# A change to a kernel

A Trainium2 kernel in Tile for eight cores. Each change is traced through the code before it is run; then its result is given, and at the end why.

## The inputs

From the reference program:

~~~python
D_MODEL = 2048
BATCH = 1
SEQ = 256
DEPTH = 2
N_MIXERS = 2
N_CONV_LAYERS = (DEPTH + 1) // 2
N_SB_LAYERS = DEPTH // 2
N_HEADS = 16
HEAD_DIM = D_MODEL // N_HEADS
CONV_WIDTH = 31
FFN_CONV_WIDTH = 3
D_FF = 5632
BLOCK_Q = 128
RMS_EPS = 1e-6
LN_EPS = 1e-5
kernel_name = "hybrid_conformer_stickbreaking_convffn_adaln"
_drawn_inputs = setup_float32
def setup_float32(seed: int = 0) -> dict:
    key = jax.random.key(0)
    ks = jax.random.split(key, 24)
    D, F = D_MODEL, D_FF
    nrm = jax.random.normal
    f32 = jnp.float32
    return {
        'x': nrm(ks[0], (BATCH, SEQ, D), f32),
        'c': nrm(ks[1], (BATCH, D), f32),
        'mix_norm_g': 1.0 + 0.01 * nrm(ks[2], (DEPTH, D), f32),
        'mix_mod_w': nrm(ks[3], (DEPTH, D, 3 * D), f32) * (0.5 * D ** -0.5),
        'mix_mod_b': 0.01 * nrm(ks[4], (DEPTH, 3 * D), f32),
        'cv_pw1_w': nrm(ks[5], (N_CONV_LAYERS, D, 2 * D), f32) * D ** -0.5,
        'cv_pw1_b': 0.01 * nrm(ks[6], (N_CONV_LAYERS, 2 * D), f32),
        'cv_dw_w': nrm(ks[7], (N_CONV_LAYERS, CONV_WIDTH, D), f32) * CONV_WIDTH ** -0.5,
        'cv_dw_b': 0.01 * nrm(ks[8], (N_CONV_LAYERS, D), f32),
        'cv_ln_g': 1.0 + 0.01 * nrm(ks[9], (N_CONV_LAYERS, D), f32),
        'cv_ln_b': 0.01 * nrm(ks[10], (N_CONV_LAYERS, D), f32),
        'cv_pw2_w': nrm(ks[11], (N_CONV_LAYERS, D, D), f32) * D ** -0.5,
        'cv_pw2_b': 0.01 * nrm(ks[12], (N_CONV_LAYERS, D), f32),
        'sb_qkv_w': nrm(ks[13], (N_SB_LAYERS, D, 3 * D), f32) * D ** -0.5,
        'sb_o_w': nrm(ks[14], (N_SB_LAYERS, D, D), f32) * D ** -0.5,
        'ffn_norm_g': 1.0 + 0.01 * nrm(ks[15], (DEPTH, D), f32),
        'ffn_mod_w': nrm(ks[16], (DEPTH, D, 3 * D), f32) * (0.5 * D ** -0.5),
        'ffn_mod_b': 0.01 * nrm(ks[17], (DEPTH, 3 * D), f32),
        'ffn_up_w': nrm(ks[18], (DEPTH, D, 2 * F), f32) * D ** -0.5,
        'ffn_dw_w': nrm(ks[19], (DEPTH, FFN_CONV_WIDTH, 2 * F), f32) * FFN_CONV_WIDTH ** -0.5,
        'ffn_dw_b': 0.01 * nrm(ks[20], (DEPTH, 2 * F), f32),
        'ffn_down_w': nrm(ks[21], (DEPTH, F, D), f32) * F ** -0.5,
        'final_norm_g': 1.0 + 0.01 * nrm(ks[22], (D,), f32),
    }
def setup_float32(seed=0):
    import zlib
    import numpy as np
    out = dict(_drawn_inputs(seed))
    spreads = {}
    factors = {'mix_norm_g': 8.0,
     'mix_mod_b': 5.209,
     'cv_pw1_b': 8.0,
     'cv_dw_b': 8.0,
     'cv_ln_g': 8.0,
     'cv_ln_b': 21.606,
     'cv_pw2_b': 8.0,
     'ffn_norm_g': 8.0,
     'ffn_mod_b': 5.09,
     'ffn_dw_b': 8.0,
     'final_norm_g': 32.481}
    for name, (base, spread) in spreads.items():
        noise = np.random.default_rng([zlib.crc32(name.encode()), seed]).standard_normal(out[name].shape)
        drawn = base * np.exp(spread * noise) if base else spread * noise
        out[name] = __import__('jax').numpy.asarray(drawn.astype(out[name].dtype))
    for name, factor in factors.items():
        out[name] = (out[name] * factor).astype(out[name].dtype)
    return out
def setup_inputs():
    return {k: jnp.asarray(v).astype(jnp.bfloat16) for k, v in setup_float32(0).items()}
~~~

## The kernel

This version passes the check below. Parts that the changes do not touch are left out, as marked.

~~~python
import math
import ml_dtypes
import numpy as np
from concourse import bass, mybir
BF = mybir.dt.bfloat16
F32 = mybir.dt.float32
AF = mybir.ActivationFunctionType
OP = mybir.AluOpType
AX = mybir.AxisListType
ALL = [list(range(8))]
D = 2048
RMS_EPS = 1e-6
LN_EPS = 1e-5
SCALE = 1.0 / math.sqrt(128.0)
ZW = 262
W1 = 32
WINDOW = 900_000
def input_shard_spec():
    m = ("core_a", "core_b", "hbm")
    return {
        "x": (None, None, m),
        "mix_norm_g": (None, m),
# ... lines 23 to 46 left out
class Kernel:
    def __init__(self, tc, nc, ins, out, cp, wp, ap, tp, pp):
        self.tc, self.nc, self.ins, self.out = tc, nc, ins, out
        self.cp, self.wp, self.ap, self.tp, self.pp = cp, wp, ap, tp, pp
        self.mid = None
        self.hold = 0
        self.wd, self.wbytes, self.wlast = [], 0, None
        self.window = WINDOW
    def mm(self):
        return self.pp.tile([128, 512], F32, name="mm", tag="mm", bufs=4)
    def cv(self):
        return self.pp.tile([128, 512], F32, name="cv", tag="cv", bufs=2)
    def ms(self):
        return self.pp.tile([128, 512], F32, name="ms", tag="ms", bufs=2)
    def junk(self, n):
        p = self.cv()
        for _ in range(n):
            self.nc.tensor.matmul(p[:, 0:128], self.eyeb, self.eyeb, start=True, stop=True)
    def wdma(self, dst, src):
        ins = self.nc.sync.dma_start(out=dst, in_=src).ins
        size = 2
        for d in dst.shape:
# ... lines 69 to 72 left out
        if self.wlast is not None:
            self.tc.add_manual_dep(
# ... lines 75 to 79 left out
        self.wd.append((ins, self.wbytes))
    def load_k(self, t, w, step=4, between=None):
        w = w.rearrange("(k p) c -> p k c", p=128)
        for k in range(0, 16, step):
            self.wdma(t[:, k : k + step, :], w[:, k : k + step, :])
            if between:
                between()
    def load_cols(self, w, col=None, between=None):
        t = self.wp.tile([128, 16, 256], BF, name="w8", tag="w8", bufs=7)
        self.load_k(t, w if col is None else w[:, bass.ds(col, 256)], between=between)
        return t
    def run(self):
        nc, ins = self.nc, self.ins
        self.setup()
        evs = []
        evs = [self.ap.tile([128, 8, ZW // 2], F32, name=f"evz{h}") for h in range(2)]
        self.evz = [evs, evs]
        self.evv = [self.ap.tile([128, 8, 256], BF, name=f"evv{h}") for h in range(2)]
        self.evr = self.evv
        self.evs = [self.ap.tile([128, 8, 3], F32, name=f"evs{h}") for h in range(2)]
        self.evf = [self.ap.tile([128, 8, 1 + h // 2], F32, name=f"evf{h}") for h in range(3)]
        self.evd = self.ap.tile([128, 8, 2], F32, name="evd")
        shared = [t[:] for t in (*evs, *self.evv, *self.evs, *self.evf, self.evd)]
        with self.tc.collective(replica_groups=ALL, shared_outs=shared, sems=34) as cc:
            self.cc = cc
            self.nsem = 0
            self.warm = self.ap.tile([128, 2], F32, name="warm")
            nc.vector.memset(self.warm[:], 0.0)
            self.gather(self.evd, self.warm[:])
            self.body()
    def gather(self, dst, src, a2a=False, cols=None):
        dst = dst if cols is None else dst[:, :, 0:cols]
        s = self.cc.sems[self.nsem]
        self.nsem += 1
        if a2a:
            inc = self.cc.remote_dma_broadcast_einops(dst[:], src, remote_sem=s, rearrange="R p S f -> S p R f")
        else:
            inc = self.cc.remote_dma_broadcast_einops(dst[:], src, remote_sem=s, repeat="R p f -> S p R f")
        self.cc.wait_inc(s, inc, acquire=[dst[:]])
    def setup(self):
        nc, ins, cp = self.nc, self.ins, self.cp
        nc.scalar.preload_act_table_set("silu_and_others")
        S1 = cp.tile([16, 128], BF, name="S1")
        nc.sync.dma_start(out=S1[:], in_=ins["c"][0].rearrange("(k p) -> k p", p=128))
        self.pid = nc.sync.partition_id()
        gpid = nc.gpsimd.partition_id()
        eye = np.eye(128, dtype=np.float32)
# ... lines 127 to 129 left out
        cstb = cp.tile([128, 3, 128], BF, name="cst_sb")
        a = nc.scalar
        a.dma_start(out=cstb[:], in_=cst[:].rearrange("p (a b) -> p a b", a=3))
        self.x_in = cp.tile([128, 2, 256], BF, name="x_in")
        a.dma_start(out=self.x_in[:], in_=ins["x"][0].rearrange("(h p) c -> p h c", p=128))
        G1 = cp.tile([10, 256], BF, name="G1")
        G2 = cp.tile([31, 256], BF, name="G2")
        G3 = cp.tile([13, 256], BF, name="G3")
        S3 = self.ap.tile([8, 2, 704], BF, name="S3", tag="rsend", bufs=2)
        g = nc.gpsimd
        mb = lambda n, p: ins[n].rearrange("l (j c) -> l j c", c=2048)[:, :, bass.ds(p * 256, 256)]
        a.dma_start(out=G2[:, :], in_=ins["cv_dw_w"][0])
        a.dma_start(out=G1[8:10, :], in_=ins["mix_norm_g"][:, :])
        g.dma_start(out=G1[0:6, :], in_=mb("mix_mod_b", gpid))
        g.dma_start(out=G1[6:8, :], in_=ins["cv_pw1_b"][0].rearrange("(j c) -> j c", c=2048)[:, bass.ds(gpid * 256, 256)])
        gv = lambda n: ins[n].rearrange("r (g c) -> r g c", g=2)[:, :, bass.ds(gpid * 704, 704)]
        g.dma_start(
            out=S3[0:6, :, :],
# ... lines 148 to 150 left out
        self.comb = cp.tile([8, 2, 64], BF, name="comb")
# ... lines 152 to 155 left out
        self.pw1 = [self.load_cols(w, self.pid * 256)]
        q = nc.sync
        small = [(G3[0:6, :], mb("ffn_mod_b", self.pid)), (G3[6:8, :], ins["ffn_norm_g"][:, :])]
        small += [(G3[8:9, :], ins["final_norm_g"][:].rearrange("(a c) -> a c", a=1))]
        small += [(G3[9 + i : 10 + i, :], ins[n][:, :]) for i, n in enumerate(("cv_dw_b", "cv_ln_g", "cv_ln_b", "cv_pw2_b"))]
        def one():
            if small:
                dst, src = small.pop(0)
                q.dma_start(out=dst, in_=src)
        self.pw1.append(self.load_cols(w, self.pid * 256 + 2048, between=one))
        self.load_mod(0, (2,), between=one)
        self.load_mod(1, (1, 0))
        self.pw2 = self.load_cols(ins["cv_pw2_w"][0])
        self.eyeb, self.neg = cstb[:, 0, :], cstb[:, 2, :]
        self.sc = cp.tile([128, 16], BF, name="sc")
        p = self.pp.tile([128, 128], BF, name="trp", tag="ms", bufs=2)
        nc.tensor.transpose(p[:, 0:16], S1[:], self.eyeb[0:16, 0:16])
        nc.scalar.activation(self.sc[:], p[:, 0:16], AF.Silu)
        f = cp.tile([128, 2, 128], F32, name="cst_f")
        nc.vector.tensor_copy(f[:], cstb[:, 0:2, :])
        self.eye, self.tri = f[:, 0, :], f[:, 1, :]
        self.oneb = cp.tile([128, 1], BF, name="oneb")
        nc.vector.memset(self.oneb[:], 1.0)
        self.ones = cp.tile([128, 128], F32, name="ones")
        nc.vector.memset(self.ones[:], 1.0)
        self.dn = [self.wp.tile([128, 6, 1024], BF, name=f"dn{q}") for q in range(2)]
        self.act = self.ap.tile([128, 6, 256], BF, name="act")
        for t in (*self.dn, self.act):
            nc.gpsimd.memset(t[64:128, 5, :], 0.0)
        self.xs = cp.tile([128, 2, 256], F32, name="xs")
        for h in range(2):
            p = self.pp.tile([128, 256], BF, name="trp", tag="ms", bufs=2)
# ... lines 188 to 190 left out
        self.V1 = cp.tile([128, 2, 10], F32, name="V1")
        self.V2 = cp.tile([128, 2, 31], F32, name="V2")
        self.V = cp.tile([128, 2, 13], F32, name="V")
        self.V3 = cp.tile([128, 11, 8], F32, name="V3")
        self.rows(G2, 31, self.V2, 0.5)
        self.dg31 = cp.tile([128, 62, 128], BF, name="dg31", tag="big")
# ... lines 197 to 199 left out
        self.wsum = cp.tile([128, 2, 11], F32, name="wsum")
    def rows(self, G, n, V, scale):
        p = self.pp.tile([128, 2, 64], BF, name="trp", tag="ms", bufs=2)
        for t in range(2):
            self.nc.tensor.transpose(p[:, t, 0:n], G[:, t * 128 : t * 128 + 128], self.eyeb[0:n, 0:n])
        self.nc.vector.tensor_scalar(out=V[:], in0=p[:, :, 0:n], scalar1=scale, scalar2=None, op0=OP.mult)
    def diag(self, out, col, e):
        if e == 0:
            self.nc.vector.tensor_scalar(out=out, in0=self.eyeb, scalar1=col, scalar2=None, op0=OP.mult)
        elif e == 1:
            self.nc.scalar.activation(out, self.eyeb, AF.Copy, scale=col)
        else:
            self.nc.gpsimd.tensor_scalar(out=out, in0=self.eyeb, scalar1=col, scalar2=None, op0=OP.mult)
    def make_dg31(self, lo, hi, engines):
        for n, i in enumerate(range(lo, hi)):
            self.diag(self.dg31[:, i, :], self.V2[:, i // 31, i % 31 : i % 31 + 1], engines[n % len(engines)])
    def load_v3(self):
# ... lines 217 to 219 left out
        p = self.pp.tile([128, 11, 8], BF, name="trp", tag="ms", bufs=2)
# ... lines 221 to 230 left out
    def dg3_jobs(self, l, dg):
        return dg, [
            lambda i=i, m=m, k=k: self.diag(
                dg[:, i, k, :], self.V3[:, m, l * 3 + k : l * 3 + k + 1], 1 if k == 1 else 0
            )
            for i, m in ((0, 0), (1, 2), (5, 10), (2, 4), (3, 6), (4, 8))
            for k in range(3)
        ]
    def load_mod(self, s, parts, between=None):
        w = self.ins["mix_mod_w" if s % 2 == 0 else "ffn_mod_w"][s // 2]
        for j in parts:
            self.mod_w[s, j] = self.load_cols(w, self.pid * 256 + 2048 * j, between)
    def mod(self, s, parts):
        nc = self.nc
# ... lines 245 to 257 left out
        V, b0 = (self.V1, 3 * (s // 2)) if s % 2 == 0 else (self.V, 3 * (s // 2))
        lo, hi = min(parts), max(parts) + 1
        m = self.cp.tile([128, 6], F32, name=f"mod{s}_{lo}")
        nc.vector.tensor_tensor(
            out=m[:, lo * 2 : hi * 2].rearrange("p (j t) -> p j t", t=2),
            in0=p[:, lo * 2 * W1 : hi * 2 * W1].rearrange("p (j t w) -> p j t w", t=2, w=W1)[:, :, :, 0],
            in1=V[:, :, b0 + lo : b0 + hi].rearrange("p t j -> p j t"),
            op=OP.add,
        )
        return m
    def mod_A(self, s, m):
        g = self.V1[:, :, 8 + s // 2] if s % 2 == 0 else self.V[:, :, 6 + s // 2]
        A = self.cp.tile([128, 2], F32, name=f"A{s}")
        self.nc.vector.scalar_tensor_tensor(
            out=A[:], in0=m[:, 2:4], scalar=1.0, in1=g, op0=OP.add, op1=OP.mult
        )
        return A
    def z_sq(self, h, dve=False):
        xs = self.xs[:, :, h * 128 : h * 128 + 128]
        sq = self.tp.tile([128, 2, 128], BF, name="sq")
        if dve:
            self.nc.vector.tensor_tensor(out=sq[:], in0=xs, in1=xs, op=OP.mult)
            return sq
        for t in range(2):
            self.nc.scalar.activation(sq[:, t, :], xs[:, t, :], AF.Square)
        return sq
    def z_ss(self, sq, p=None):
        p = self.ms() if p is None else p
        for t in range(2):
            self.nc.tensor.matmul(p[:, 0:1], sq[:, t, :], self.oneb[:], start=t == 0, stop=t == 1)
        return p
    def send_z(self, s, h, m, A, p=None, dve=False):
        nc = self.nc
        payf = self.ap.tile([128, ZW // 2], F32, name="pay", tag="pay", bufs=2)
# ... lines 292 to 302 left out
        def rest():
            if p is None:
                self.put_ss(payf, self.z_ss(sq))
            self.gather(self.evz[s % 2][h], payf[:])
        return rest
    def send_parts(self, s, h, m, A, mg, dve=False):
        nc = self.nc
        payf = self.ap.tile([128, ZW // 2], F32, name="pay", tag="pay", bufs=2)
        pv = payf[:].bitcast(BF)[:, 0:260].rearrange("p (t f) -> p t f", t=2)
        ev = self.evz[s % 2][h]
        nc.gpsimd.tensor_copy(pv[:, :, 128:130], m[:, 0:2].unsqueeze(2).to_broadcast([128, 2, 2]))
        ga = self.tp.tile([128, 2], F32, name="ga")
        nc.vector.tensor_tensor(out=ga[:], in0=mg[:, 4:6], in1=A[:], op=OP.mult)
        xa = []
        for t in range(2):
            xa.append(self.tp.tile([128, 128], F32, name="cy", bufs=10))
# ... lines 319 to 326 left out
        def square():
            sq.append(self.z_sq(h, dve))
        def part(t, p):
            nc.vector.scalar_tensor_tensor(
                out=pv[:, t, 0:128], in0=p[:, 0:128], scalar=ga[:, t : t + 1], in1=xa[t][:], op0=OP.mult, op1=OP.add
            )
            self.gather(ev[:, :, t * 65 : t * 65 + 65], payf[:, t * 65 : t * 65 + 65])
        def rest():
            self.put_ss(payf, self.z_ss(sq[0]))
            self.gather(ev[:, :, 130:131], payf[:, 130:131])
        return part, square, rest
    def put_ss(self, payf, p):
        self.nc.vector.tensor_scalar(
            out=payf[:, 130:131], in0=p[:, 0:1], scalar1=1.0 / D, scalar2=RMS_EPS / 8, op0=OP.mult, op1=OP.add
        )
    def do_mid(self):
        if self.hold:
            self.hold -= 1
            return
        f, self.mid = self.mid, None
        if f:
            f()
    def rsqrt(self, x, side=None):
        v = self.nc.vector
        y = self.tp.tile([128, 3], F32, name="rsy")
        t = self.tp.tile([128, 2], F32, name="rst")
        xh = self.tp.tile([128, 1], F32, name="rsx")
# ... lines 354 to 370 left out
    def rsqrt_ln(self, x):
        y = self.tp.tile([128, 2], F32, name="rsl")
        self.nc.scalar.activation(y[:, 0:1], x[:], AF.Ln)
        self.nc.scalar.activation(y[:, 1:2], y[:, 0:1], AF.Exp, scale=-0.5)
        return y[:, 1:2]
    def rstd_a(self, s, h, ln=False):
        ss = self.tp.tile([128, 1], F32, name="ss")
        self.nc.vector.tensor_reduce(out=ss[:], in_=self.evz[s % 2][h][:, :, 130], axis=AX.X, op=OP.add)
        return self.rsqrt_ln(ss) if ln else self.rsqrt(ss)
    def rstd_b(self, y):
        nc = self.nc
        p = self.ms()
        nc.tensor.matmul(p[:, 0:128], y.to_broadcast([128, 128]), self.eye, start=True, stop=True)
        r = self.ap.tile([128, 128], F32, name="rbc", tag="rbc", bufs=3)
        nc.scalar.copy(r[:], p[:, 0:128])
        return r
    def proj(self, s, h, lhs):
        p = self.mm()
        n = 129 if h == 0 else 128
        ev = self.evz[s % 2][h][:].bitcast(BF)
        for k in range(16):
            t, r = divmod(k, 8)
            self.nc.tensor.matmul(p[:, 0:n], lhs(2 * r + t), ev[:, r, t * 130 : t * 130 + n], start=k == 0, stop=k == 15)
        return p
    def body(self):
        pss = [self.z_ss(self.z_sq(h), self.cv()) for h in range(2)]
        m0 = self.mod(0, (1, 0))
        A0 = self.mod_A(0, m0)
        for h in range(2):
            self.send_z(0, h, m0, A0, pss[h])()
        self.junk(30)
        self.make_dg31(33, 62, (0, 0, 1))
        self.conformer()
        self.ffn(0)
        self.attention()
        self.ffn(1)
    def load_pw1(self):
        w = self.ins["cv_pw1_w"][0]
        self.pw1 = [self.load_cols(w, self.pid * 256 + 2048 * j) for j in range(2)]
    def conformer(self):
# ... lines 411 to 419 left out
        gp = self.ap.tile([128, 2, 286], BF, name="gp")
        nc.vector.memset(gp[:, :, 0:30], 0.0)
        self.bias1 = self.cp.tile([128, 4], F32, name="bias_pw1")
        self.hb1 = self.cp.tile([128, 2], F32, name="hb_pw1")
        self.cvb = self.ap.tile([128, 2, 2, 128], F32, name="cvb", tag="cvq")
        tile = lambda h, j, t: self.proj(0, h, lambda k: self.pw1[j][:, k, t * 128 : t * 128 + 128])
        y = self.rstd_a(0, 0)
        pv = [tile(0, 0, 0), tile(0, 0, 1)]
# ... lines 428 to 437 left out
        self.dg0, dg0 = self.dg3_jobs(0, self.cp.tile([128, 6, 3, 128], BF, name="dg3_0"))
# ... lines 439 to 448 left out
        def ln(h):
            lns[h] = self.ln_a(h)
        self.conv_tile(1, 0, gp, lambda: ln(0))
        self.ln_b(0, *lns[0])
        msc = self.mod(1, (1,))
        A1 = self.mod_A(1, msc)
        m1 = self.mod(1, (0,))
        gb = self.tp.tile([128, 2], F32, name="gb")
# ... lines 457 to 463 left out
        part, square, rest = self.send_parts(1, 0, m1, A1, mg)
        self.colproj(self.pw2, 0, mg, lambda: self.conv_stats(1), part)
        square()
        self.junk(14)
# ... lines 468 to 471 left out
        def second():
            self.colproj(self.pw2, 1, mg)
            self.mid = self.send_z(1, 1, m1, A1, dve=True)
        self.second = [(1, lambda: self.ln_b(1, *lns[1])), (6, second)]
    def glu_val(self, h, t, pv, r):
        nc = self.nc
        bv = self.bias1[:, t : t + 1]
        if h == 0:
            nc.vector.tensor_tensor(out=bv, in0=pv[:, 128:129], in1=self.V1[:, t, 6:7], op=OP.add)
        vt = self.tp.tile([128, 128], F32, name="vt", bufs=4)
        nc.vector.tensor_tensor(out=vt[:], in0=pv[:, 0:128], in1=r[:], op=OP.mult)
        nc.scalar.activation(vt[:], vt[:], AF.Identity, bias=bv)
        return vt
    def glu_gate(self, h, t, pg, r, vt, gp):
# ... lines 486 to 491 left out
        gt = self.tp.tile([128, 128], F32, name="gt", bufs=2)
# ... lines 493 to 497 left out
    def conv_tile(self, h, t, gp, mid=None):
# ... lines 499 to 510 left out
        if t == 0:
            self.vb = self.tp.tile([128, 2, 2, 128], BF, name="cvsb", bufs=2)
# ... lines 513 to 516 left out
    def conv_stats(self, h):
        nc = self.nc
        p = self.ms()
        for i in range(2):
            for t in range(2):
                nc.tensor.matmul(p[:, i : i + 1], self.vb[:, i, t, :], self.oneb[:], start=t == 0, stop=t == 1)
        st = self.tp.tile([128, 3], F32, name="lnst")
        nc.vector.tensor_scalar(out=st[:, 0:2], in0=p[:, 0:2], scalar1=1.0 / D, scalar2=None, op0=OP.mult)
        nc.vector.tensor_scalar(out=st[:, 2:3], in0=p[:, 0:1], scalar1=-1.0 / D, scalar2=None, op0=OP.mult)
        self.gather(self.evs[h], st[:])
    def ln_a(self, h):
        nc = self.nc
        v = self.cvb[:, h]
        st = self.tp.tile([128, 5], F32, name="lnr")
        nc.vector.tensor_reduce(out=st[:, 0:3], in_=self.evs[h][:].rearrange("p r c -> p c r"), axis=AX.X, op=OP.add)
        p = self.ms()
        bc = lambda i: p[:, i * 128 : i * 128 + 128].unsqueeze(1).to_broadcast([128, 2, 128])
        nc.tensor.matmul(p[:, 0:128], st[:, 0:1].to_broadcast([128, 128]), self.eye, start=True, stop=True)
        nc.vector.scalar_tensor_tensor(
            out=st[:, 3:4], in0=st[:, 0:1], scalar=st[:, 2:3], in1=st[:, 1:2], op0=OP.mult, op1=OP.add
        )
        nc.vector.tensor_scalar(out=st[:, 4:5], in0=st[:, 3:4], scalar1=0.0, scalar2=LN_EPS, op0=OP.max, op1=OP.add)
        rs = self.rsqrt(st[:, 4:5], lambda: nc.vector.tensor_tensor(out=v, in0=v, in1=bc(0), op=OP.subtract))
        return p, rs
    def ln_b(self, h, p, rs):
        nc = self.nc
        v = self.cvb[:, h]
        nc.tensor.matmul(p[:, 128:256], rs.to_broadcast([128, 128]), self.eye, start=True, stop=True)
        pay = self.ap.tile([128, 2, 128], BF, name="payv", tag="payv", bufs=2)
        for t in range(2):
            nc.vector.scalar_tensor_tensor(
                out=v[:, t, :], in0=v[:, t, :], scalar=self.V[:, t, 10:11], in1=p[:, 128:256], op0=OP.mult, op1=OP.mult
            )
            nc.scalar.activation(pay[:, t, :], v[:, t, :], AF.Silu, bias=self.V[:, t, 11:12])
            self.gather(self.evv[h][:, :, t * 128 : t * 128 + 128], pay[:, t, :])
    def colproj(self, w, h, mg, between=None, after=None):
        nc = self.nc
        for t in range(2):
            p = self.mm()
            for k in range(16):
                tt, r = divmod(k, 8)
                if t == 0 and k == 12 and between:
                    between()
                nc.tensor.matmul(
                    p[:, 0:128],
# ... lines 562 to 572 left out
    def load_up(self, l):
        w = self.ins["ffn_up_w"][l]
        self.up = [self.wp.tile([128, 16, n], BF, name=f"up{q}", tag=f"up{q}") for q, n in enumerate((768, 640))]
        for q, parts in enumerate((((0, 320), (5888, 448)), ((320, 384), (5632, 256)))):
            o = 0
            for c0, n in parts:
                self.load_k(self.up[q][:, :, o : o + n], w[:, bass.ds(self.pid * 704 + c0, n)], 4 if n < 320 else 2)
                o += n
    def load_down(self, l):
        w = self.ins["ffn_down_w"][l]
        self.window = WINDOW + 600_000
        for q in range(2):
            t = self.dn[q]
            for c in range(0, 1024, 512):
                cs = slice(q * 1024 + c, q * 1024 + c + 512)
                ts = slice(c, c + 512)
                self.wdma(t[:, 0:2, ts], w[0:256, cs].rearrange("(k p) c -> p k c", p=128))
                self.wdma(t[:, 2:5, ts], w[320:704, cs].rearrange("(k p) c -> p k c", p=128))
                self.wdma(t[0:64, 5, ts], w[256:320, cs])
        self.window = WINDOW
    def ffn(self, l):
        nc = self.nc
        s = 2 * l + 1
        up, dn, act = self.up, self.dn, self.act
        if l == 0:
            self.load_up(1)
            self.load_mod(3, (2,))
        u = self.big[:, 0 : 11 * 258].rearrange("p (m c) -> p m c", m=11)
        if l == 0:
            self.dg1, dg1 = self.dg3_jobs(
                1, self.big[:, 3072 : 3072 + 18 * 128].rearrange("p (i k c) -> p i k c", i=6, k=3)
            )
        dg = self.dg1 if l else self.dg0
        C = self.ap.tile([128, 11], F32, name="C", tag="C")
        S = self.ap.tile([128, 11], F32, name="S", tag="S")
# ... lines 608 to 624 left out
        def on_pe(m, h):
            return m % 2 == 0 and m not in ((0, 2) if h else (4, 6))
        def conv_a(m, h):
            y = self.tp.tile([128, 128], F32, name="cy", bufs=10)
            ys[m, h] = y
            if not on_pe(m, h):
                nc.scalar.activation(
                    y[:],
                    u[:, m, h * 128 : h * 128 + 128],
                    AF.Identity,
                    scale=self.V3[:, m, l * 3 : l * 3 + 1],
                    bias=C[:, m : m + 1],
                )
            return y
# ... lines 639 to 656 left out
        def conv_c(m, h):
            hs = slice(h * 128, h * 128 + 128)
            if m == 10:
                y, p = ys.pop((m, h)), ys.pop(("p", h))
                nc.vector.scalar_tensor_tensor(
                    out=act[0:64, 5, hs],
                    in0=p[64:128, 0:128],
                    scalar=C[64:128, m : m + 1],
# ... lines 665 to 667 left out
                )
            elif (m ^ 1, h) in done:
                a, b = ys.pop((m, h)), ys.pop((m ^ 1, h))
                nc.vector.tensor_tensor(out=act[:, m // 2, hs], in0=a[:], in1=b[:], op=OP.mult)
            done.add((m, h))
        done = set()
        wait, pa, pb, pc = [], [], [], []
        def ups(h, ms):
            out = []
            for m in ms:
                def job(m=m):
                    q, c = where[m]
                    p = self.proj(s, h, lambda k: up[q][:, k, c : c + 128])
                    self.do_mid()
                    wait.append((m, h, p))
                    if h in rb:
                        ev()
                out.append(job)
            return out
        def ev():
            while wait:
                m, h, p = wait.pop(0)
                evac(m, h, p)
                step()
                pa.append((m, h, conv_a(m, h)))
        def step(lag=2):
            while pc:
                conv_c(*pc.pop(0))
            while len(pa) > lag:
                j = pa.pop(0)
                conv_b(*j)
                pc.append(j[:2])
        def flush():
            step(0)
            while pc:
                conv_c(*pc.pop(0))
        def ra(h):
            st["y", h] = self.rstd_a(s, h, l == 1 and h == 0)
        def rbj(h):
            rb[h] = self.rstd_b(st["y", h])
            ev()
        def down(h):
            send = []
            def job(M):
                if not send:
                    send.append(self.ap.tile([128, 8, 256], BF, name="rsend", tag="rsend", bufs=2))
                p = self.mm()
                for i, k in enumerate((0, 1, 5, 2, 3, 4)):
                    nc.tensor.matmul(
                        p[:, 0:128],
                        dn[M // 8][:, k, (M % 8) * 128 : (M % 8) * 128 + 128],
                        act[:, k, h * 128 : h * 128 + 128],
                        start=i == 0,
                        stop=i == 5,
# ... lines 722 to 729 left out
                if M == 15:
                    self.gather(self.evr[h], send[0][:], a2a=True)
            return [lambda M=M: job(M) for M in range(16)]
        def down_q(q):
            send = []
            def job(r):
                if not send:
                    send.append(self.ap.tile([128, 8, 128], BF, name="rsendq", tag="rsend", bufs=2))
                p = self.mm()
                for t in range(2):
                    M = r * 2 + t
                    for i, k in enumerate((0, 1, 5, 2, 3, 4)):
                        nc.tensor.matmul(
                            p[:, t * 64 : t * 64 + 64],
                            dn[M // 8][:, k, (M % 8) * 128 : (M % 8) * 128 + 128],
                            act[:, k, 128 + q * 64 : 192 + q * 64],
                            start=i == 0,
                            stop=i == 5,
# ... lines 748 to 753 left out
                if r == 7:
                    self.gather(self.evr[1][:, :, q * 128 : q * 128 + 128], send[0][:], a2a=True)
            return [lambda r=r: job(r) for r in range(8)]
        def resid_q(q):
            p = self.ms()
            for r in range(8):
                nc.tensor.matmul(
                    p[:, 0:128], self.eyeb, self.evr[1][:, r, q * 128 : q * 128 + 128], start=r == 0, stop=r == 7
                )
            for t in range(2):
                x = self.xs[:, t, 128 + q * 64 : 192 + q * 64]
                nc.vector.scalar_tensor_tensor(
                    out=x,
                    in0=p[:, t * 64 : t * 64 + 64],
                    scalar=st["g"][:, 4 + t : 5 + t],
                    in1=x,
                    op0=OP.mult,
                    op1=OP.add,
                )
        st = {}
        def gate():
            st["g"] = self.mod(s, (2,))
        def resid(h):
            p = self.ms()
            for r in range(8):
                nc.tensor.matmul(p[:, 0:256], self.eyeb, self.evr[h][:, r, :], start=r == 0, stop=r == 7)
            add(h, p)
        def add(h, p):
            for t in range(2):
                x = self.xs[:, t, h * 128 : h * 128 + 128]
                nc.vector.scalar_tensor_tensor(
                    out=x,
                    in0=p[:, t * 128 : t * 128 + 128],
                    scalar=st["g"][:, 4 + t : 5 + t],
                    in1=x,
                    op0=OP.mult,
                    op1=OP.add,
                )
        A, B = (5, 7, 9, 0, 2, 10), (4, 6, 8, 1, 3)
        A0, B0 = (0, 2, 10, 5, 7, 9), (4, 6, 8, 1, 3)
        a0 = ups(0, A0)
        b0 = ups(0, B0)
        jobs = [a0[0], lambda: ra(0), a0[1], lambda: rbj(0)] + a0[2:]
        jobs[3], jobs[4] = jobs[4], jobs[3]
        for i, f in reversed(self.second):
            jobs.insert(i, f)
        u1 = ups(1, A)
        jobs += b0[:2] + [lambda: ra(1), b0[2], u1[0], u1[1], lambda: rbj(1)] + u1[2:] + b0[3:] + ups(1, B)
        d0 = down(0)
        jobs += [d0.pop(0), flush]
        d0.append(lambda: nc.scalar.preload_act_table_set("natural_log_exp_and_others"))
        if l == 0:
            def mods2():
                self.m2 = self.mod(2, (1, 0))
                self.A2 = self.mod_A(2, self.m2)
            def gate2():
                self.mg2 = self.mod(2, (2,))
            def mods3():
                self.m3 = self.mod(3, (1, 0))
                self.A3 = self.mod_A(3, self.m3)
            def res(h):
                resid(h)
                self.mid = self.send_z(2, h, self.m2, self.A2)
            d1 = down(1)
            jobs += d0 + [gate, mods2, gate2] + d1[:4] + [lambda: res(0)] + d1[4:]
            for i, j in enumerate(jobs):
                j()
                if i > 20 and dg1:
                    dg1.pop(0)()
            self.load_down(1)
            self.second = lambda: res(1)
            self.mods3 = mods3
        else:
            def res0():
                resid(0)
                self.mid = self.send_final(0)
                self.hold = 1
            def fin_y():
                st["y0"] = self.final_a(0)
                for t in range(2):
                    self.diag(self.dgate[:, t, :], st["g"][:, 4 + t : 5 + t], t)
            d2, d3 = down_q(0), down_q(1)
            jobs += d0 + [gate] + d2 + [res0] + d3[:6] + [fin_y, lambda: resid_q(0), lambda: self.final_b(0, st["y0"], 0, 1, 0)] + d3[6:]
            for j in jobs:
                j()
            self.outq = self.cp.tile([128, 2, 8, 256], BF, name="outq", tag="big")
            y0 = st["y0"]
            self.final_b(0, y0, 1, 2, 0)
            self.junk(10)
            rest = self.send_quarter(0)
            self.final_b(0, y0, 2, 3, 1)
            self.final_b(0, y0, 3, 4, 0)
            rest()
            self.junk(5)
            y2 = self.last_quarter()
            self.quarter_out(0, y2)
            self.quarter_out(1, self.final_c())
    def attention(self):
        nc = self.nc
        T = self.ap.tile([128, 6, 256], BF, name="qkvT", tag="cvq")
        vtok = self.ap.tile([128, 2, 2, 128], BF, name="vtok")
        bias = self.cp.tile([128, 6], F32, name="bias_qkv")
        st = {}
        def tile(h, m):
            w = self.qkv[m // 2]
            p = self.proj(2, h, lambda k: w[:, k, (m % 2) * 128 : (m % 2) * 128 + 128])
            self.do_mid()
            return p
        def evac(h, m, p):
            if h == 0:
                nc.scalar.copy(bias[:, m : m + 1], p[:, 128:129])
            tmp = self.tp.tile([128, 128], F32, name="qt")
            nc.vector.tensor_tensor(out=tmp[:], in0=p[:, 0:128], in1=st["r", h][:], op=OP.mult)
            nc.scalar.activation(T[:, m, h * 128 : h * 128 + 128], tmp[:], AF.Identity, bias=bias[:, m : m + 1])
        def vtr(h):
            p = self.pp.tile([128, 256], BF, name="trp", tag="ms", bufs=2)
            for hd in range(2):
                nc.tensor.transpose(p[:, hd * 128 : hd * 128 + 128], T[:, 4 + hd, h * 128 : h * 128 + 128], self.eyeb)
            nc.vector.tensor_copy(vtok[:, h, :, :], p[:].rearrange("p (a b) -> p a b", a=2))
        def score(h):
            nb = h + 1
            n = nb * 256
            zp = self.mm()
            for b in range(nb):
                for hd in range(2):
                    c = (b * 2 + hd) * 128
                    nc.tensor.matmul(
                        zp[:, c : c + 128],
                        T[:, 2 + hd, b * 128 : b * 128 + 128],
                        T[:, hd, h * 128 : h * 128 + 128],
                        start=True,
                        stop=True,
                    )
            ze = self.ap.tile([128, 2, 512], F32, name="ze", tag="rsend", bufs=2)
            z, e = ze[:, 0, :], ze[:, 1, :]
            d = slice(h * 256, h * 256 + 256)
            nc.vector.scalar_tensor_tensor(
                out=z[:, d].rearrange("p (a b) -> p a b", a=2),
                in0=zp[:, d].rearrange("p (a b) -> p a b", a=2),
                scalar=SCALE,
                in1=self.neg.unsqueeze(1).to_broadcast([128, 2, 128]),
                op0=OP.mult,
                op1=OP.add,
            )
            if h == 1:
                nc.vector.tensor_scalar(out=z[:, 0:256], in0=zp[:, 0:256], scalar1=SCALE, scalar2=None, op0=OP.mult)
            for b in reversed(range(nb)):
                d = slice(b * 256, b * 256 + 256)
                nc.scalar.activation(e[:, d], z[:, d], AF.Abs)
                nc.scalar.activation(e[:, d], e[:, d], AF.Exp, scale=-1.0)
                nc.scalar.activation(e[:, d], e[:, d], AF.Ln, bias=1.0)
            st["ze", h] = z, e
        def softplus(h):
            z, e = st["ze", h]
            for b in reversed(range(h + 1)):
                d = slice(b * 256, b * 256 + 256)
                nc.vector.scalar_tensor_tensor(
                    out=e[:, d], in0=z[:, d], scalar=0.0, in1=e[:, d], op0=OP.max, op1=OP.add
                )
        def stick(h):
            nb = h + 1
            z, sp = st["ze", h]
            a = self.tp.tile([128, 512], BF, name="a", bufs=2)
            for b in reversed(range(nb)):
                d = slice(b * 256, b * 256 + 256)
                sps = self.mm() if b == nb - 1 else self.cv()
                nc.tensor.matmul(sps[:, 0:256], self.tri, sp[:, d], start=True, stop=b == nb - 1)
                if b < nb - 1:
                    nc.tensor.matmul(sps[:, 0:256], self.ones[:], sp[:, 256:512], start=False, stop=True)
                nc.vector.tensor_tensor(out=z[:, d], in0=z[:, d], in1=sps[:, 0:256], op=OP.subtract)
                nc.scalar.activation(a[:, d], z[:, d], AF.Exp)
            st["a", h] = a
        def mix(h):
            nb = h + 1
            a = st["a", h]
            op = self.cv()
            for hd in range(2):
                for b in range(nb):
# ... lines 932 to 935 left out
            pay = self.ap.tile([128, 256], BF, name="payv", tag="payv", bufs=2)
            nc.vector.tensor_copy(pay[:], op[:, 0:256])
            self.gather(self.evv[h], pay[:])
        y = self.rstd_a(2, 0, True)
        ps = [tile(0, 0), tile(0, 1)]
        st["r", 0] = self.rstd_b(y)
        for m in range(2):
            evac(0, m, ps[m])
        for m in range(2, 4):
            evac(0, m, tile(0, m))
        self.second()
        evac(0, 4, tile(0, 4))
        score(0)
        p5 = tile(0, 5)
        softplus(0)
        evac(0, 5, p5)
        self.mods3()
        stick(0)
        vtr(0)
        y = self.rstd_a(2, 1, True)
        ps = [tile(1, 0)]
        mix(0)
        ps.append(tile(1, 1))
        st["r", 1] = self.rstd_b(y)
        evac(1, 0, ps[0])
        evac(1, 1, ps[1])
        for m in range(2, 4):
            evac(1, m, tile(1, m))
        part, square, self.mid = self.send_parts(3, 0, self.m3, self.A3, self.mg2, dve=True)
        self.colproj(self.ow, 0, self.mg2, lambda: score(1), part)
        square()
        evac(1, 4, tile(1, 4))
        p5 = tile(1, 5)
        softplus(1)
        evac(1, 5, p5)
        stick(1)
        def end():
            vtr(1)
            mix(1)
            nc.scalar.preload_act_table_set("silu_and_others")
        def second():
            self.colproj(self.ow, 1, self.mg2)
            self.mid = self.send_z(3, 1, self.m3, self.A3, dve=True)
        self.second = [(2, end), (6, second)]
    def send_final(self, h):
        nc = self.nc
        xs = self.xs[:, :, h * 128 : h * 128 + 128]
        xg = self.tp.tile([128, 2, 128], BF, name="xg")
        sq = self.z_sq(h)
        for t in range(2):
            nc.vector.tensor_scalar(
                out=xg[:, t, :], in0=xs[:, t, :], scalar1=self.V[:, t, 8:9], scalar2=None, op0=OP.mult
            )
        def rest():
            pt = self.pp.tile([128, 256], BF, name="trp2", tag="cv", bufs=2)
            pay = self.ap.tile([128, 256], BF, name="payv", tag="payv", bufs=2)
            p = self.z_ss(sq)
            for t in range(2):
                nc.tensor.transpose(pt[:, t * 128 : t * 128 + 128], xg[:, t, :], self.eyeb)
            st = self.tp.tile([128, 1], F32, name="fss")
            nc.vector.tensor_scalar(
                out=st[:], in0=p[:, 0:1], scalar1=1.0 / D, scalar2=RMS_EPS / 8, op0=OP.mult, op1=OP.add
            )
            self.gather(self.evf[h], st[:])
            nc.vector.tensor_copy(pay[:], pt[:])
            self.gather(self.evz[0][h], pay[:].bitcast(F32), cols=128)
        return rest
    def final_a(self, h):
        ss = self.tp.tile([128, 1], F32, name="ss")
        self.nc.vector.tensor_reduce(out=ss[:], in_=self.evf[h][:, :, 0], axis=AX.X, op=OP.add)
        return self.rsqrt_ln(ss)
    def final_rows(self):
        nc = self.nc
        self.big = self.cp.tile([128, 62 * 128], BF, name="big", tag="big")
        self.dgate = self.big[:, 5504:5760].rearrange("p (t c) -> p t c", t=2)
        self.gain = self.big[0:64, 5760:6016]
        self.eps = self.cp.tile([64, 1], F32, name="eps")
        nc.vector.memset(self.eps[:], RMS_EPS)
        p = self.ms()
        for t in range(2):
            c = slice(t * 128, t * 128 + 128)
            nc.tensor.matmul(
                p[0:64, c], self.V[:, t, 8:9].to_broadcast([128, 64]), self.eye, start=True, stop=True
            )
        nc.scalar.copy(self.gain[:], p[0:64, 0:256])
    def last_quarter(self):
        nc = self.nc
        ps = [self.ms(), self.ms()]
        pay = self.ap.tile([128, 256], BF, name="payv", tag="payv", bufs=2)
        sq = self.tp.tile([128, 2, 128], BF, name="sqq", tag="sq")
        s2 = self.tp.tile([128, 2], F32, name="fs2")
        cs = [slice(t * 128, t * 128 + 128) for t in range(2)]
        for t in range(2):
            nc.tensor.matmul(ps[t][0:64, 0:128], self.xs[:, t, 192:256], self.eye, start=True, stop=False)
        ev = self.evv[0][0:64].bitcast(F32)
        self.fin.append(ev)
        def square(t):
            nc.scalar.activation(
                sq[0:64, t, :], ps[t][0:64, 0:128], AF.Square, scale=D**-0.5, accum_out=s2[0:64, t : t + 1]
            )
        def z(t):
            nc.vector.tensor_tensor(out=pay[0:64, cs[t]], in0=ps[t][0:64, 0:128], in1=self.gain[:, cs[t]], op=OP.mult)
            self.gather(ev[:, :, t * 64 : t * 64 + 64], pay[0:64, cs[t]].bitcast(F32))
        for t in range(2):
            for r in range(8):
                nc.tensor.matmul(
                    ps[t][0:64, 0:128],
                    self.evr[1][:, r, 128 + t * 64 : 192 + t * 64],
                    self.dgate[:, t, :],
                    start=False,
                    stop=r == 7,
                )
            if t == 0:
                z(0)
                square(0)
        square(1)
        self.gather(self.evf[2][0:64], s2[0:64, :])
        y = self.final_a(1)
        z(1)
        return y
    def final_c(self):
        nc = self.nc
        ss = self.tp.tile([128, 1], F32, name="ss")
        nc.vector.tensor_reduce(
            out=ss[0:64], in_=self.evf[2][0:64].rearrange("p r c -> p (r c)"), axis=AX.X, op=OP.add
        )
        y = self.tp.tile([128, 2], F32, name="rsl")
        nc.scalar.activation(y[0:64, 0:1], ss[0:64], AF.Ln, bias=self.eps[:])
        nc.scalar.activation(y[0:64, 1:2], y[0:64, 0:1], AF.Exp, scale=-0.5)
        return y[:, 1:2]
    def send_quarter(self, q):
        nc = self.nc
        c = slice(128 + q * 64, 192 + q * 64)
        xg = self.tp.tile([128, 128], BF, name="xgq", tag="xg")
        sq = self.tp.tile([128, 2, 2, 64], BF, name="sqq", tag="sq")
        for t in range(2):
            x = self.xs[:, t, c]
            nc.scalar.activation(sq[:, t], x.unsqueeze(1).to_broadcast([128, 2, 64]), AF.Square)
            nc.vector.tensor_scalar(
                out=xg[:, t * 64 : t * 64 + 64], in0=x, scalar1=self.V[:, t, 8:9], scalar2=None, op0=OP.mult
            )
        def rest():
            p = self.ms()
            for t in range(2):
                nc.tensor.matmul(
                    p[:, 0:1], sq[:, t].rearrange("p a b -> p (a b)"), self.oneb[:], start=t == 0, stop=t == 1
                )
            pt = self.pp.tile([128, 256], BF, name="trp2", tag="cv", bufs=2)
            nc.tensor.transpose(pt[:, 0:128], xg[:], self.eyeb)
            st = self.tp.tile([128, 1], F32, name="fss")
            nc.vector.tensor_scalar(
                out=st[:], in0=p[:, 0:1], scalar1=1.0 / D, scalar2=RMS_EPS / 8, op0=OP.mult, op1=OP.add
            )
            self.gather(self.evf[1 + q], st[:])
            pay = self.ap.tile([128, 256], BF, name="payv", tag="payv", bufs=2)
            for t in range(2):
                nc.vector.tensor_copy(pay[0:64, t * 128 : t * 128 + 128], pt[t * 64 : t * 64 + 64, 0:128])
            if q == 0:
                self.fin = [self.evz[0][1][0:64, :, 0:128]]
            else:
                self.fin.append(self.evv[0][0:64].bitcast(F32))
            self.gather(self.fin[q], pay[0:64, :].bitcast(F32))
        return rest
    def quarter_out(self, q, y):
        nc = self.nc
        ev = self.fin[q].bitcast(BF)
        o = self.outq[0:64, q]
        rows = self.out[0, 128 + q * 64 : 192 + q * 64]
        nc.scalar.activation(o[:, 6:8, :], ev[:, 6:8, :], AF.Copy, scale=y[0:64])
        for lo, hi in ((0, 2), (2, 8)) if q else ((0, 8),):
            for i in range(lo, min(hi, 6), 2):
                d = slice(i, i + 2)
                nc.vector.tensor_scalar(out=o[:, d, :], in0=ev[:, d, :], scalar1=y[0:64], scalar2=None, op0=OP.mult)
            nc.sync.dma_start(
                out=rows[:, lo * 256 : hi * 256], in_=o[:, lo:hi, :].rearrange("p r c -> p (r c)")
            )
    def final_b(self, h, y, lo, hi, act):
        nc = self.nc
        ev = self.evz[0][h][:, :, 0:128].bitcast(BF)
        if lo == 0:
            self.o = self.ap.tile([128, 8, 256], BF, name=f"o{h}", tag="rsend", bufs=2)
        o = self.o
        for i in range(lo, hi):
            d = slice(i * 2, i * 2 + 2)
            if act:
                nc.scalar.activation(o[:, d, :], ev[:, d, :], AF.Copy, scale=y)
            else:
                nc.vector.tensor_scalar(out=o[:, d, :], in0=ev[:, d, :], scalar1=y, scalar2=None, op0=OP.mult)
            if i % 2:
                i //= 2
                nc.sync.dma_start(
                    out=self.out[0, h * 128 : h * 128 + 128, i * 1024 : i * 1024 + 1024],
                    in_=o[:, i * 4 : i * 4 + 4, :].rearrange("p r c -> p (r c)"),
                )
~~~

## The check

Each version is built for the chip and then run in the instruction-level simulator with its race detector on. The run must end, and the outputs must be finite and agree with the reference within bounds. A version can fail by a data race, a semaphore race, a deadlock, NaN or inf, wrong values, a read of memory that it has not written, or a refusal by the build. The simulator fills memory that was never written with NaN and refuses most reads of bytes that still belong to an earlier tile. Tile gives a tile its slot at its first write; tiles of one tag take their slots in the order in which the code first writes them, while other ready work may be reordered; a deadlock over slots is found when the kernel is built.

## Change 1, to the kernel above

~~~diff
--- before.py
+++ after.py
@@ -836,17 +836,18 @@
             jobs += d0 + [gate] + d2 + [res0] + d3[:6] + [fin_y, lambda: resid_q(0), lambda: self.final_b(0, st["y0"], 0, 1, 0)] + d3[6:]
             for j in jobs:
                 j()
-            self.outq = self.cp.tile([128, 2, 8, 256], BF, name="outq", tag="big")
+            self.outq = self.big[:, 0:4096].rearrange("p (q r c) -> p q r c", q=2, r=8)
             y0 = st["y0"]
-            self.final_b(0, y0, 1, 2, 0)
             self.junk(10)
             rest = self.send_quarter(0)
+            self.final_b(0, y0, 1, 2, 0)
             self.final_b(0, y0, 2, 3, 1)
-            self.final_b(0, y0, 3, 4, 0)
+            store = self.final_b(0, y0, 3, 4, 0, True)
             rest()
             self.junk(5)
-            y2 = self.last_quarter()
-            self.quarter_out(0, y2)
+            y2 = self.last_quarter(lambda y: self.quarter_dve(0, y, 0))
+            self.quarter_out(0, y2, 2)
+            store()
             self.quarter_out(1, self.final_c())
     def attention(self):
         nc = self.nc
@@ -1018,7 +1019,7 @@
                 p[0:64, c], self.V[:, t, 8:9].to_broadcast([128, 64]), self.eye, start=True, stop=True
             )
         nc.scalar.copy(self.gain[:], p[0:64, 0:256])
-    def last_quarter(self):
+    def last_quarter(self, between):
         nc = self.nc
         ps = [self.ms(), self.ms()]
         pay = self.ap.tile([128, 256], BF, name="payv", tag="payv", bufs=2)
@@ -1036,6 +1037,7 @@
         def z(t):
             nc.vector.tensor_tensor(out=pay[0:64, cs[t]], in0=ps[t][0:64, 0:128], in1=self.gain[:, cs[t]], op=OP.mult)
             self.gather(ev[:, :, t * 64 : t * 64 + 64], pay[0:64, cs[t]].bitcast(F32))
+        y = self.final_a(1)
         for t in range(2):
             for r in range(8):
                 nc.tensor.matmul(
@@ -1048,9 +1050,9 @@
             if t == 0:
                 z(0)
                 square(0)
+                between(y)
         square(1)
         self.gather(self.evf[2][0:64], s2[0:64, :])
-        y = self.final_a(1)
         z(1)
         return y
     def final_c(self):
@@ -1096,20 +1098,23 @@
                 self.fin.append(self.evv[0][0:64].bitcast(F32))
             self.gather(self.fin[q], pay[0:64, :].bitcast(F32))
         return rest
-    def quarter_out(self, q, y):
+    def quarter_dve(self, q, y, i):
+        o = self.outq[0:64, q, i : i + 2]
+        ev = self.fin[q].bitcast(BF)[:, i : i + 2, :]
+        self.nc.vector.tensor_scalar(out=o, in0=ev, scalar1=y[0:64], scalar2=None, op0=OP.mult)
+    def quarter_out(self, q, y, done=0):
         nc = self.nc
         ev = self.fin[q].bitcast(BF)
         o = self.outq[0:64, q]
         rows = self.out[0, 128 + q * 64 : 192 + q * 64]
         nc.scalar.activation(o[:, 6:8, :], ev[:, 6:8, :], AF.Copy, scale=y[0:64])
         for lo, hi in ((0, 2), (2, 8)) if q else ((0, 8),):
-            for i in range(lo, min(hi, 6), 2):
-                d = slice(i, i + 2)
-                nc.vector.tensor_scalar(out=o[:, d, :], in0=ev[:, d, :], scalar1=y[0:64], scalar2=None, op0=OP.mult)
+            for i in range(max(lo, done), min(hi, 6), 2):
+                self.quarter_dve(q, y, i)
             nc.sync.dma_start(
                 out=rows[:, lo * 256 : hi * 256], in_=o[:, lo:hi, :].rearrange("p r c -> p (r c)")
             )
-    def final_b(self, h, y, lo, hi, act):
+    def final_b(self, h, y, lo, hi, act, hold=False):
         nc = self.nc
         ev = self.evz[0][h][:, :, 0:128].bitcast(BF)
         if lo == 0:
@@ -1122,8 +1127,11 @@
             else:
                 nc.vector.tensor_scalar(out=o[:, d, :], in0=ev[:, d, :], scalar1=y, scalar2=None, op0=OP.mult)
             if i % 2:
-                i //= 2
-                nc.sync.dma_start(
-                    out=self.out[0, h * 128 : h * 128 + 128, i * 1024 : i * 1024 + 1024],
-                    in_=o[:, i * 4 : i * 4 + 4, :].rearrange("p r c -> p (r c)"),
-                )
+                def store(i=i // 2):
+                    nc.sync.dma_start(
+                        out=self.out[0, h * 128 : h * 128 + 128, i * 1024 : i * 1024 + 1024],
+                        in_=o[:, i * 4 : i * 4 + 4, :].rearrange("p r c -> p (r c)"),
+                    )
+                if hold:
+                    return store
+                store()
~~~

### Trace

1. The diff, hunk by hunk.
- `ffn`, l == 1 tail: `outq` changes from a new tile of tag "big" to a view of `self.big`, columns 0 to 4095. `final_b(0, y0, 1, 2, 0)` moves behind `send_quarter(0)`. The last `final_b` returns its store, which is called after `quarter_out(0, y2, 2)`. `last_quarter` receives a callback.
- `last_quarter`: `y = self.final_a(1)` moves ahead of the matmul loop, and `between(y)` runs after `square(0)` in the t == 0 trip.
- `quarter_dve` is new; `quarter_out` gains `done` and calls it.
- `final_b` gains `hold`, and its store becomes a closure.
No PSUM tag, gather or semaphore index is added.

2. Does the view have the right shape? `self.big` is [128, 62 * 128] = [128, 7936] bf16. The slice 0:4096 splits as q=2, r=8, c=256, and 2*8*256 = 4096. `self.outq[0:64, q, i : i + 2]` gives [64, 2, 256]; `self.outq[0:64, q]` gives [64, 8, 256], as the former tile gave. Row starts are even offsets of a bf16 tile, so element alignment holds.

3. What else lives in `big`? `u` is columns 0 to 11*258-1 = 2837. `dg1` is 3072 to 3072+2304-1 = 5375. `dgate` is 5504 to 5759 and `gain` is 5760 to 6015. `outq` q=0 is 0 to 2047 and q=1 is 2048 to 4095. So `outq` covers `u` and the front of `dg1`, and leaves `dgate` and `gain` alone. The last two matter, because `last_quarter` still reads `dgate` (t == 1 matmuls) and `gain` (`z(1)`) after the early `quarter_dve`. Disjoint columns settle that.

4. Are `u` and `dg1` dead when `outq` is first written? Their readers are the conv steps of ffn(1), run through `ev`, `step` and `flush`. The list has `jobs += [d0.pop(0), flush]`, and everything in `d2`, `res0` and `d3` follows. `flush` drains `pa` and `pc`. The first write of `outq` is `between(y)` in `last_quarter`, after `for j in jobs`. Views of one tile carry tracked write-after-read dependencies, so any ACT, PE or DVE reader of these columns is waited for. Parts of `evac` and `conv_b` are left out, but they are called only from these jobs.

5. Would the old form have been impossible here? A new tile of tag "big" written inside `last_quarter` would need the old tile's release, while `dgate` and `gain` are still to be read. The view removes the new slot, so no slot is requested and that cycle cannot arise. Tag "big" printed elsewhere is `dg31`, and `big` itself in `final_rows`; both precede. The space requirement does not grow.

6. `final_a(1)` moved: who writes `evf[1]`? `send_quarter(0)` has `self.gather(self.evf[1 + q], st[:])` with q = 0, inside `rest()`. `rest()` is called before `last_quarter`. The gather carries `acquire=[dst[:]]`, so the reduce over `self.evf[h][:, :, 0]` with h = 1 comes behind the arrival. `evf[1]` has shape [128, 8, 1], so column 0 exists on all partitions.

7. Can the earlier wait lock the cores together? DVE now waits for `evf[1]` from all cores before `z(0)`, and for `fin[0]` in `quarter_dve` before `z(1)`. Each core's `evf[1]` payload needs `z_ss` matmuls, the squares and one DVE `tensor_scalar`; its `fin[0]` payload needs the transpose and two DVE copies. All are written before `last_quarter`, and none depends on `z(0)`, `evf[2]` or `z(1)`. On ACT, Ln and Exp now precede `square(0)`, and they depend only on the same early gather. No path leads from a later send back to an earlier one.

8. Does the gather order shift the semaphores? The sequence stays `evf[1]`, `fin[0]`, `z(0)`, `evf[2]`, `z(1)`; `final_a` takes no semaphore. Each takes the same `self.nsem` as before.

9. Is `fin[0]` the right buffer in the callback? `rest()` sets `self.fin = [self.evz[0][1][0:64, :, 0:128]]`. `last_quarter` does `self.fin.append(ev)`, leaving index 0 alone. Bitcast to bf16 it is [64, 8, 256], so `[:, 0:2, :]` matches the output. The scalar `y[0:64]` is a [64, 1] fp32 column. Input, scalar and output start at partition 0 in SBUF, legal for the Vector engine, and there is only one tensor input.

10. Is quarter 0 fully written before its DMA? `quarter_dve(0, y, 0)` writes r 0 to 1. `quarter_out(0, y2, 2)` runs (lo, hi) = (0, 8): `range(max(0, 2), 6, 2)` gives 2 and 4, thus r 2 to 5; ACT writes 6 to 7. All eight are present. For q = 1, done = 0: (0, 2) gives 0; (2, 8) gives 2 and 4; ACT writes 6 to 7. Nothing stale from `u` remains in the bytes sent.

11. The "rsl" and "ss" tiles: do their orders change? `y0` is last read in `final_b(0, y0, 3, 4, 0)`, before `final_a(1)` first writes its tiles. `y2` is last read in `quarter_out(0, ...)`, before `final_c` writes. The order of first writes is unchanged, and each older tile's readers still precede the newer writer even with a single slot.

12. `final_b` trips. Call (1, 2): i = 1, odd, hold False, `store()` with i = 0, writing columns 0 to 1023 from r 0 to 3; r 0 to 1 came from the job list call and r 2 to 3 from this call. Call (2, 3): i = 2, no store, ACT writes r 4 to 5. Call (3, 4): r 6 to 7, then `return store` with the default i bound to 1 and `o` the current tile. The result is callable, and `store()` sends columns 1024 to 2047 from r 4 to 7. Other callers ignore the return of None.

13. Could `o` lose its slot before the delayed store? It has tag "rsend". After it no printed code in the tail writes a tile of that tag: `send_quarter` and `last_quarter` use "payv", "sq", "xg", "cv", "ms", "fss", "fs2", "ss" and "rsl". The store's read is therefore safe, and its DRAM rows 0 to 127 are disjoint from the quarter rows 128 to 255.

14. `send_quarter` ahead of `final_b(…1, 2…)`: it reads `xs` columns 128 to 191, updated by `resid_q(0)` in the job list. `final_b` touches `evz[0][0]` and `o`. The two do not meet.

15. PSUM: `between` adds no PSUM access. `ps[1]`'s open group in its own bank is undisturbed; `ps[0]` has stopped before `z(0)` and `square(0)`. The Trainium skill's page on PSUM has `first_mm` clear bits only in the bank it writes, and two live tiles occupy separate banks.

16. Weighing. No fault was found. The riskiest access is the early write of `outq` over `u` and `dg1` while `dgate` and `gain` are still live; the offsets `5504:5760` and `5760:6016` against `0:4096` close it, with `flush` ahead for the old data. The unseen lines of `evac` and `conv_b` leave a small doubt. The forecast is that the version should pass.

Verdict before the run: it passes the check (chance of passing: 88 in 100).

### Result

The version passed the check.

## Why change 1 passed

A near version deadlocked:

~~~text
concourse.bass_interp.DeadlockException: Deadlock detected!
Tile outq_3853 (needed by I-3934, InstActivation from kernel.py::1110) is waiting for a slot of tag 'big' of pool 'const' (bufs=1); all of that tag's slots are held by big_1154.
If the tiles on a line above must be live at the same time, raise bufs= for their tag or give some of them another tag.
Core 0, ins I-3931, InstTensorTensor from kernel.py::1038 deadlocked waiting for instruction I-3919, InstTensorScalarPtr from kernel.py::1104 to start in instruction I-3931
[cut]
~~~

From that version to this one:

~~~diff
--- before.py
+++ after.py
@@ -837,5 +837,5 @@
             for j in jobs:
                 j()
-            self.outq = self.cp.tile([128, 2, 8, 256], BF, name="outq", tag="big")
+            self.outq = self.big[:, 0:4096].rearrange("p (q r c) -> p q r c", q=2, r=8)
             y0 = st["y0"]
             self.junk(10)
~~~

The riskiest place is the first write of `outq`. `between(y)` now runs `quarter_dve` in the t == 0 trip, before the t == 1 matmuls read `self.dgate` and `z(1)` reads `self.gain`; both are views of `big`. What keeps this right is `self.outq = self.big[:, 0:4096].rearrange(...)`. No slot is requested, and columns 0 to 4095 miss `dgate` (5504 to 5759) and `gain` (5760 to 6015). The bytes covered held `u` and part of `dg1`, whose conv steps `ev`, `step` and `flush` issued earlier.

The near version differs only in that line. There `outq` is a tile of tag 'big', and the message gives that tag one slot (bufs=1), "held by big_1154". It says the `InstTensorTensor` I-3931 waits for I-3919, the `InstTensorScalarPtr`. Counted from the hunk headers, line 1038 is the `tensor_tensor` of `z` and line 1104 the `tensor_scalar` of `quarter_dve`; as `z(0)` is issued before `between(y)`, I-3931 is `z(1)` behind `quarter_dve`'s write of `outq`. The message names I-3934, at line 1110 the later write of `outq` in `quarter_out`, as needing the tile, but `quarter_dve`'s earlier write needs the same slot. That write needs `big` released, but `big` is not released until `z(1)` has read `gain`, and `z(1)` is kept behind it on the Vector engine: the message has I-3931 wait for I-3919 to start. So the cycle closes.

The kernel before the change kept the separate tile safely, since `quarter_out` first wrote `outq` only after `z(1)`. The rule comes from the message and the code's order.

On a chip. No chip run of this version is shown, and a pass in the simulator leaves that open.

The trace in hindsight. The forecast was right. Steps 3 to 5 decided it: the column ranges recount correctly (11*258 = 2838; 3072 + 2304 = 5376), and step 5 names the slot cycle that the near version met. One detail is false: step 7 says the `evf[1]` payload "needs `z_ss` matmuls", but `rest` in `send_quarter` issues its own two matmuls on `sq[:, t]` and never calls `z_ss`; the conclusion stands. Step 4 rested partly on `evac` and `conv_b` of `ffn`, and it says that parts of them are left out, while neither definition is printed at all; the pass settles that doubt for the simulator, as it does the earlier wait on `evf[1]` in step 7 and the delayed store in step 13.

To carry over. When a change moves the first write of a tile earlier in a one-slot tag, check whether any read of the slot's present holder has to wait for that write, as one kept behind it on the same engine does; if the tile becomes a view of the holder instead, check its columns against every view still to be read.
